# A change to a kernel

A Trainium2 kernel in Tile. Each change is traced through the code before it is run; then its result is given, and at the end why.

## The inputs

From the reference program:

~~~python
D_MODEL = 1024
BATCH = 1
SEQ = 512
DEPTH = 1
N_META = 16
D_MIX = 2 * D_MODEL
D_SSD = D_MIX // 2
SSD_HEAD_DIM = 64
SSD_HEADS = D_SSD // SSD_HEAD_DIM
SSD_GROUPS = 2
SSD_HEADS_PER_GROUP = SSD_HEADS // SSD_GROUPS
SSD_STATE = 128
SSD_CONV = 4
SSD_CHUNK = 256
D_XBC = D_SSD + 2 * SSD_GROUPS * SSD_STATE
D_S5 = D_MIX - D_SSD
S5_GROUP_WIDTH = 16
S5_GROUPS = D_S5 // S5_GROUP_WIDTH
S5_STATE = 64
D_FF = 4 * D_MODEL
D_IN_PROJ = D_SSD + D_XBC + SSD_HEADS + D_S5
NORM_EPS = 1e-5
DT_MIN = 0.001
DT_MAX = 0.1
_first_inputs = first_inputs
_narrow_inputs = first_inputs
DEPTH_2 = 2
CTX_LEN = 256
GRID_W = 64
CONV_DIM = 512
CONV_K = 31
NA_HEADS = 8
HEAD_DIM = 64
NA_DIM = NA_HEADS * HEAD_DIM
NA_KH_MAX = 8
NA_KW = 16
ROPE_THETA = 10000.0
FFN_DIM = 2816
FFN_CONV_K = 3
N_BRANCH = 2
EPS = 1e-6
GLU_END = 2 * CONV_DIM
QKV_END = GLU_END + 3 * NA_DIM
IN_DIM = QKV_END + N_BRANCH * D_MODEL
_drawn_inputs = setup_inputs
def setup_inputs(seed=0):
    out = dict(first_inputs(seed))
    for name, value in second_inputs(seed + 1).items():
        if name != "x":
            out[name + "_2"] = value
    return out
def setup_inputs(seed=0):
    import zlib
    import numpy as np
    out = dict(_drawn_inputs(seed))
    spreads = {}
    factors = {'lam_re': 6.675,
     'ctx_2': 2.748,
     'norm1_g_2': 8.0,
     'conv_dw_b_2': 8.0,
     'conv_ln_g_2': 8.0,
     'conv_ln_b_2': 8.0,
     'na_rpb_2': 8.0,
     'norm2_g_2': 6.392,
     'ffn_dw_b_2': 6.896,
     'final_norm_g_2': 2.837}
    for name, (base, spread) in spreads.items():
        noise = np.random.default_rng([zlib.crc32(name.encode()), seed]).standard_normal(out[name].shape)
        drawn = base * np.exp(spread * noise) if base else spread * noise
        out[name] = jnp.asarray(drawn.astype(out[name].dtype))
    for name, factor in factors.items():
        out[name] = (out[name] * factor).astype(out[name].dtype)
    return out
~~~

## The kernel

This version passes the check below. Parts that the changes do not touch are left out, as marked.

~~~python
from itertools import chain
import numpy as np
import concourse.bacc as bacc
import concourse.bass as bass
import concourse.tile as tile
from concourse import mybir
from concourse.bass_utils import run_bass_kernel_spmd
F32 = mybir.dt.float32
F32R = mybir.dt.float32r
I32 = mybir.dt.int32
AF = mybir.ActivationFunctionType
ALU = mybir.AluOpType
AX = mybir.AxisListType
PSUM = bass.MemoryType.PSUM
DRAM = bass.MemoryType.DRAM
P = 128
META = 16
SEQ = 512
TOK = META + SEQ
HALF = TOK // 2
NCH = TOK // 8
D = 1024
CTX = 256
FFN = 2816
FT = FFN // P
S5U = (0, 2, 4, 6, 1, 3, 5, 7)
CHUNKS = [(0, META)] + [(META + P * i, P) for i in range(4)]
MAGIC = 12582912.0
TWO_PI = 6.283185307179586
def feat(v):
    v = np.asarray(v)
    return np.ascontiguousarray(v.reshape(-1, P).T)
def wpack(w, kt=8, cols=P):
    k, n = w.shape
    return np.ascontiguousarray(
        w.reshape(k // (kt * P), kt, P, n // cols, cols).transpose(0, 3, 2, 1, 4)
    ).reshape(k // (kt * P), n // cols, P, kt * cols)
def wpack_list(w, kts, cols=P):
    out, r = [], 0
    for kt in kts:
        out.append(wpack(w[r * P:(r + kt) * P], kt, cols)[0])
        r += kt
    return out
VEC_FIELDS = [
# ... lines 45 to 51 left out
VEC = {}
# ... lines 53 to 56 left out
NVEC = _o
NVEC1 = VEC["final"][0]
ROWV = {"dt_bias": (0, 16), "a_log": (16, 16), "d_ssd": (32, 16), "log_step": (48, 64),
        "lam_re": (112, 64), "lam_im": (176, 64)}
NROW = 240
CST = {"ident": (0, 128), "tri": (128, 128), "perm": (256, 128), "ones": (384, 128),
       "cidx": (512, 66), "sgn": (578, 1), "kidx": (579, 9)}
NCST = 588
# ... lines 65 to 95 left out
    br, bi, cr, ci = bt(x["b_re"]), bt(x["b_im"]), ct(x["c_re"]), ct(x["c_im"])
# ... lines 97 to 128 left out
BANDS = [0, 8, 24, 32]
KTS = [6, 6, 6, 4]
MTS = [7, 7, 6, 6, 6]
def rope_tables():
    f = np.float32
    inv = f(10000.0) ** (-np.arange(0, 32, 2, dtype=f) / f(32))
    t = np.arange(SEQ)
    ang = [(p.astype(f)[:, None] * inv[None, :]).astype(f) for p in (t // 64, t % 64)]
    cos, sin = np.zeros((P, SEQ), f), np.zeros((P, SEQ), f)
    for p in range(P):
        d = p % 64
        a = ang[d // 32][:, d % 16]
        cos[p] = np.cos(a)
        sin[p] = np.sin(a) * f(-1 if d % 32 < 16 else 1)
    return cos, sin
# ... lines 144 to 157 left out
    return np.stack(out, axis=1)
class Builder:
    AHEAD = 100
    CONV = (600, 300)
    ADALOW, CXCONV = 0, 0
    RAW = 2
    HL = 3
    TABLES = 5
    ADA1 = 12
    PACE = {"ada": 0.55, "mix": 1.1}
    KEEP = 8
    SPLIT = 70
    CV = ((), (0, 1), (2, 3), (), ())
    SC = 0
    UB = (1, 0)
    MB = 0
    GL = (1, 2, 1, 2, 2)
    ORDER = "xPPxSPxSxPSxPxSPSzPSxxPSxzxxSrrzrxdrzrrrre"
    NF = (1, 0)
    SIDE = (1, 2, 2)
    FILL = (2, 2, 2, 2)
    def __init__(self, tc, I, out, tap=None):
        self.tc, self.nc, self.I, self.out = tc, tc.nc, I, out
        self.tapf = tap
        self.count = 0
        self.alt = False
    def tap(self, name, ap):
        if self.tapf:
            self.tapf(self, name, ap)
    def W(self, name, *idx, cols=1024, part=0, tags=None):
# ... lines 188 to 193 left out
        with self.tc.high_priority(offset=self.AHEAD):
            raw = self.wp.tile([P, 1024], F32, tag="raw", name=f"raw{i}", bufs=self.RAW)[:, :cols]
            nc.sync.dma_start(raw, src[:, part * cols:(part + 1) * cols])
        with self.tc.high_priority(offset=self.SPLIT):
            part = lambda k: (
                self.wp.tile([P, 1024], F32R, tag="w" + k, name=f"w{k}{i}", bufs=self.HL)[:, :cols]
# ... lines 200 to 205 left out
    def mm3(self, ps, w, x, first, last):
        mm = self.nc.tensor.matmul
        mm(ps, w[0], x[0], start=first, stop=False)
        mm(ps, w[0], x[1], start=False, stop=False)
        mm(ps, w[1], x[0], start=False, stop=last)
    def gemm(self, w, xs, segs, first=True, last=True, m=P):
        n = len(xs)
        for k in range(n):
            c = slice(k * m, (k + 1) * m)
            for ps, s in segs:
                self.mm3(ps, (w[0][:, c], w[1][:, c]), (xs[k][0][:, s], xs[k][1][:, s]),
                         first and k == 0, last and k == n - 1)
    def a(self, name, dt=F32, cols=TOK, tag="a"):
        if tag == "vp":
            self.alt = not self.alt
            tag = "vb" if self.alt else "p"
        size, bufs = self.tags[tag]
        if tag in ("b4", "s2"):
            return getattr(self, tag)(name, cols)
        return self.ap.tile([P, size], dt, tag=tag, name=name, bufs=bufs)[:, :cols]
    def b4(self, name, cols=1152):
        return self.bp.tile([P, 1152], F32, tag="b4", name=name, bufs=self.B4)[:, :cols]
    def s2(self, name, cols=TOK, dt=F32):
        return self.bp.tile([P, 576], dt, tag="s2", name=name, bufs=self.S2)[:, :cols]
    def gps(self, name):
        return self.gp.tile([P, 512], F32, tag="g", name=name)
    def bank(self, name, i):
        return (self.mps if self.UB[i] else self.gps)(name)
    def mps(self, name):
        return self.mp.tile([P, 512], F32, tag="m", name=name)
    def small(self, name, cols, dt=F32):
        return self.sp.tile([P, self.SM], dt, tag="sm", name=name)[:, :cols]
    def split(self, name, src, scale=None, cols=SEQ, tag="a"):
        nc = self.nc
        if self.tags.get(tag, (SEQ,))[0] >= 2 * cols and cols <= SEQ // 2:
            both = self.a(name, F32R, 2 * cols, tag)
            hi, lo = both[:, :cols], both[:, cols:]
        else:
            hi = self.a(name + "h", F32R, cols, tag)
            lo = self.a(name + "l", F32R, cols, tag)
        if scale is None:
            nc.scalar.copy(hi, src)
            nc.vector.tensor_sub(lo, src, hi.bitcast(F32))
        else:
            nc.scalar.activation(hi, src, AF.Copy, scale=scale)
            nc.vector.scalar_tensor_tensor(lo, src, scale, hi.bitcast(F32),
                                           op0=ALU.mult, op1=ALU.subtract)
        return hi, lo
    def rsqrt(self, name, src, scale, eps):
        V = self.nc.vector
# ... lines 256 to 261 left out
        V.tensor_scalar(t, v.bitcast(I32), 1, None, op0=ALU.logical_shift_right)
# ... lines 263 to 269 left out
    def run(self, steps, fill=lambda: None):
        while True:
            try:
                next(steps)
            except StopIteration as e:
                return e.value
            fill()
    def sumsq(self, *args, **kw):
        self.run(self.sumsq_steps(*args, **kw))
    def sumsq_steps(self, name, xs, n, ps, tag, slices=None, base=0, square=True, scale=None,
# ... lines 280 to 283 left out
        K = len(xs)
# ... lines 285 to 310 left out
        ps, o, base = None, 0, 0
# ... lines 312 to 324 left out
    def C(self, name):
        o, n = CST[name]
        return self.cst[:, o:o + n]
    def vec(self, name, i, n=1):
        o, _ = VEC[name]
        if o < NVEC1:
            return self.vect[:, o + i:o + i + n]
        return self.vect2[:, o - NVEC1 + i:o - NVEC1 + i + n]
    def row(self, name):
        o, n = ROWV[name]
        return self.rowv[:, o:o + n]
    def exp_acc(self, name, x, n):
        V = self.nc.vector
# ... lines 338 to 343 left out
        V.tensor_scalar(k, xc, 1.4426950408889634, MAGIC, op0=ALU.mult, op1=ALU.add)
        V.tensor_scalar(k, k, MAGIC, None, op0=ALU.subtract)
# ... lines 346 to 350 left out
        V.tensor_scalar(ki, k, 127.0, None, op0=ALU.add)
        V.tensor_scalar(ki, ki, 23, None, op0=ALU.logical_shift_left)
        V.scalar_tensor_tensor(p, p, 1.0, ki.bitcast(F32), op0=ALU.add, op1=ALU.mult)
        return p
    def setup(self):
        nc = self.nc
        self.cst = self.kp.tile([P, NCST], F32, name="cst")
        self.vect = self.kp.tile([P, NVEC1], F32, name="vect")
        self.rowv = self.bp.tile([P, NROW], F32, name="rowv")
        self.hT = [self.kp.tile([P, TOK], F32, name=f"hT{k}") for k in range(8)]
# ... lines 361 to 364 left out
        self.vect2 = self.kp.tile([P, NVEC - NVEC1], F32, name="vect2")
# ... lines 366 to 368 left out
    def in_proj(self):
        nc = self.nc
        V, A, T = nc.vector, nc.scalar, nc.tensor
        xs = []
        pss = self.mps("ss1")
# ... lines 374 to 378 left out
        rs = self.bp.tile([P, 8], F32, name="rs1k")
        A.copy(rs[:, :5], y)
        self.rs1 = rs
        rsb = self.bp.tile([P, TOK], F32, name="rsb1")
        self.bcast("rsb1b", [(rs[:, i:i + 1], n) for i, (_, n) in enumerate(CHUNKS)], rsb)
        self.xs, self.rsb = xs, rsb
        hs = [slice(0, HALF), slice(HALF, TOK)]
        self.uD = [self.dp.tile([P, TOK], F32, name=f"uD{m}") for m in range(8)]
        self.yD = [self.dp.tile([P, SEQ], F32, name=f"yD{m}") for m in range(8)]
# ... lines 388 to 403 left out
    def dt_proj(self):
        nc = self.nc
        V, A, T = nc.vector, nc.scalar, nc.tensor
        hs = [slice(0, HALF), slice(HALF, TOK)]
        w = self.W("w_dt", 0, cols=128)
        ps = [self.gps(f"dt_{i}") for i in range(2)]
# ... lines 410 to 424 left out
        A.activation(e, e, AF.Exp, scale=-1.0)
        V.tensor_scalar(z, e, 2.0, None, op0=ALU.add)
# ... lines 427 to 432 left out
        V.scalar_tensor_tensor(q, q, 1.0, z, op0=ALU.add, op1=ALU.mult)
        dt = self.bp.tile([P, 80], F32, name="dt")
        V.tensor_scalar(dt, v, 0.0, None, op0=ALU.max)
        V.scalar_tensor_tensor(dt, q, 2.0, dt, op0=ALU.mult, op1=ALU.add)
        self.dt = dt
    def dt_scan(self):
        nc = self.nc
        V, A, T = nc.vector, nc.scalar, nc.tensor
# ... lines 441 to 443 left out
        dta = self.bp.tile([P, 80], F32, name="dta")
# ... lines 445 to 452 left out
        acs = self.bp.tile([P, 160], F32, name="acs")
        A.copy(acs, pa[:, :160])
        ex = self.bp.tile([P, 240], F32, name="acsx")
# ... lines 456 to 458 left out
        dte = self.bp.tile([P, 80], F32, name="dte")
# ... lines 460 to 463 left out
        at = self.s2("acTs", P)
        A.copy(at[:64], pt[:64, :P])
        self.aD = self.dp.tile([64, P], F32, name="aD")
# ... lines 467 to 470 left out
    def xbc_proj(self, f):
        nc = self.nc
        V, A = nc.vector, nc.scalar
        hs = [slice(0, HALF), slice(HALF, TOK)]
        w = self.W("w_xbc", f)
        ps = [self.gps(f"xbc{f}_{i}") for i in range(2)]
        self.gemm(w, self.xs, [(ps[i][:, :HALF], hs[i]) for i in range(2)])
        xr = self.bp.tile([P, TOK + 3], F32, tag="xr", name=f"xr{f}", bufs=2)
# ... lines 479 to 517 left out
    def ssd_chunk(self, i):
        nc = self.nc
        V, A, T = nc.vector, nc.scalar, nc.tensor
        o, n = CHUNKS[i]
        ident = self.C("ident")
# ... lines 523 to 603 left out
    def ssd_out(self):
        T = self.nc.tensor
# ... lines 606 to 616 left out
    def s5_tables(self):
        nc = self.nc
        V, A = nc.vector, nc.scalar
# ... lines 620 to 628 left out
        V.tensor_scalar(n, n, MAGIC, None, op0=ALU.subtract)
# ... lines 630 to 645 left out
        self.r8 = self.bp.tile([P, 64], F32, name="r8")
        self.mag8 = self.bp.tile([P, 64], F32, name="mag8")
# ... lines 648 to 690 left out
    def sincos(self, f, t, sn, cs):
        V, A = self.nc.vector, self.nc.scalar
        V.tensor_scalar(t, f, MAGIC, MAGIC, op0=ALU.add, op1=ALU.subtract)
        V.tensor_sub(f, f, t)
        A.activation(cs, f, AF.Sin, scale=TWO_PI / 2)
        A.activation(sn, f, AF.Sin, scale=TWO_PI)
        A.activation(cs, cs, AF.Square)
        V.tensor_scalar(cs, cs, -2.0, 1.0, op0=ALU.mult, op1=ALU.add)
    def s5_prepare(self, m):
        nc = self.nc
        V, A, T = nc.vector, nc.scalar, nc.tensor
# ... lines 702 to 706 left out
        X = self.b4(f"X{m}", 1024)
# ... lines 708 to 724 left out
        Y = self.b4(f"Y{m}")
# ... lines 726 to 748 left out
        V.tensor_tensor(d3, d3, self.C("ident")[:16, :16].unsqueeze(1).to_broadcast([16, 8, 16]),
                        op=ALU.mult)
        V.tensor_add(Kt[:16, :, 0:16], Kt[:16, :, 0:16], d3)
        M = self.M5[m % len(self.M5)]
# ... lines 753 to 756 left out
    def s5_scan(self, m, mats):
        nc = self.nc
        V, A, T = nc.vector, nc.scalar, nc.tensor
# ... lines 760 to 767 left out
        U = self.hT[S5U[m]]
        S, R = self.s2(f"S{m}"), t
        hf = [slice(0, HALF), slice(HALF, TOK)]
        for q in range(2):
# ... lines 772 to 776 left out
            A.copy(S[:, hf[q]], ps[:, :HALF])
            pp = self.mps(f"Sp{m}_{q}")
            T.matmul(pp[:, :HALF], self.C("perm"), S[:, hf[q]], start=True, stop=True)
            V.tensor_mul(f[:, hf[q]], pp[:, :HALF], sn[:, hf[q]])
            V.tensor_mul(R[:, hf[q]], S[:, hf[q]], cs[:, hf[q]])
        V.tensor_add(R, R, f)
        m8 = f
        A.copy(v3(m8), self.mag8[:, gs].unsqueeze(2).to_broadcast([P, 8, NCH]))
        nc.gpsimd.memset(v3(m8)[:, :, 0:1], 0.0)
        Z = S
        V.tensor_tensor_scan(Z, m8, R, 0.0, op0=ALU.mult, op1=ALU.add)
        for q in range(2):
            pp = self.mps(f"Zp{m}_{q}")
            T.matmul(pp[:, :HALF], self.C("perm"), Z[:, hf[q]], start=True, stop=True)
            V.tensor_mul(f[:, hf[q]], pp[:, :HALF], sn[:, hf[q]])
            V.tensor_mul(R[:, hf[q]], Z[:, hf[q]], cs[:, hf[q]])
        V.tensor_sub(R, R, f)
        py = self.mps(f"y5{m}")
        for g in range(8):
            T.matmul(py[:, g * 64:(g + 1) * 64], M[:, g, :], U[:, g * NCH + 2:(g + 1) * NCH],
# ... lines 797 to 799 left out
        ye = self.s2(f"ye{m}", 512)
        A.copy(ye, py)
        nc.sync.dma_start(self.yD[m], ye)
    def s5_result(self, m):
        nc = self.nc
        V, A = nc.vector, nc.scalar
# ... lines 806 to 811 left out
        yv = yt.rearrange("p (t c) -> p c t", t=8)
        A.copy(tc8(hi), yv)
        V.tensor_sub(tc8(lo), yv, tc8(hi.bitcast(F32)))
        self.y5.append((hi, lo))
        self.tap(f"y5g{m}", hi.bitcast(F32))
    def glu(self):
        nc = self.nc
        V, A = nc.vector, nc.scalar
        al = slice(0, SEQ)
        v = []
        hb = self.bp.tile([P, 16], F32, name="hb")
        V.tensor_scalar(hb, self.vec("b_glu", 0, 16), 0.5, None, op0=ALU.mult)
        for i in range(8):
            pg = self.gps(f"glug{i}")
            self.gemm(self.W("w_glu", 8 + i), self.y5, [(pg, al)])
            s = self.s2(f"gs{i}", 512)
            A.activation(s, pg, AF.Tanh, scale=0.5, bias=hb[:, 8 + i:9 + i])
            pa = self.gps(f"glua{i}")
            self.gemm(self.W("w_glu", i), self.y5, [(pa, al)])
            vt = self.s2(f"v5{i}", SEQ)
            A.activation(vt, pa, AF.Identity, scale=0.5, bias=hb[:, i:i + 1])
            V.scalar_tensor_tensor(vt, s, 1.0, vt, op0=ALU.add, op1=ALU.mult)
            v.append(vt)
            yield
        pss = self.mps("ssv")
        self.sumsq("sv", v, SEQ, pss, "f")
        rs = self.rsqrt("rsv", pss[:, :4], 1.0 / D, 1e-5)
        self.rsv = self.bcast("rsbv", [(rs[:, i:i + 1], P) for i in range(4)],
                              self.s2("rsvb", SEQ))
# ... lines 841 to 844 left out
    def out_proj(self, half, mix, side):
        V = self.nc.vector
# ... lines 847 to 858 left out
    def mlp(self):
        nc = self.nc
        V, A = nc.vector, nc.scalar
        al = slice(0, SEQ)
        h = [t[:, META:] for t in self.hT]
        xs = [self.split(f"hg{k}", h[k], self.vec("g_mlp", k), tag="h") for k in range(8)]
        pss = self.mps("ssm")
        self.sumsq("sm", h, SEQ, pss, "t", apart=True)
        rs = self.rsqrt("rsm", pss[:, :4], 1.0 / D, 1e-5)
        rsb = self.bcast("rsbm", [(rs[:, i:i + 1], P) for i in range(4)],
                         self.a("rsbm", F32, SEQ, "t"))
        j = 0
        for c, kt in enumerate(MTS):
            hid = []
            for f in range(kt):
                ps = (self.mps if self.MB else self.gps)(f"up{c}_{f}")
                self.gemm(self.W("w_up", j), xs, [(ps, al)])
                j += 1
                r = self.a(f"r{c}_{f}", F32, SEQ, "t")
                V.scalar_tensor_tensor(r, ps, 0.0, rsb, op0=ALU.max, op1=ALU.mult)
                A.activation(r, r, AF.Square)
                hid.append(self.split(f"hd{c}_{f}", r, tag="gt"))
# ... lines 881 to 886 left out
    def ada(self, l, rtag, wtag, jtag, tiles):
        nc = self.nc
        V, A = nc.vector, nc.scalar
        kinds = ("lat", "ctx")
        if (l, "lat") not in self.mod:
            for kind in kinds:
                self.mod[l, kind] = self.kp.tile([P, 48], F32, name=f"mod{l}{kind}")
        H = D // 2
        rows = {}
        for i, kind in enumerate(kinds):
            rows[kind] = []
            for h in range(2):
                r = self.a(f"sc{l}{tiles[0]}{kind}{h}", F32, H, rtag)
                nc.sync.dma_start(r, self.I["cond"][i:i + 1, h * H:(h + 1) * H].to_broadcast([P, H]))
                s = self.a(f"sj{l}{tiles[0]}{kind}{h}", F32, H, jtag)
                A.activation(s, r, AF.Tanh, scale=0.5)
                V.scalar_tensor_tensor(r, s, 1.0, r, op0=ALU.add, op1=ALU.mult)
                rows[kind].append(r)
        for t in tiles:
            live = [k for k in kinds if k == "lat" or l == 0 or t < 16]
            part = self.small(f"ap{l}{t}", 2)
            for h in range(2):
                with self.tc.high_priority(offset=self.AHEAD):
# ... lines 910 to 918 left out
    def ada_end(self, l):
        V = self.nc.vector
# ... lines 921 to 932 left out
    def rms_bcast(self, *args, fill=lambda: None, **kw):
        fill()
        steps = self.rms_steps(*args, **kw)
        next(steps)
        return self.run(steps, fill)
    def rms_steps(self, name, xs, n, eps, dim=D, tag="t", dst=None, apart=False):
        pss = self.mps(name + "ss")
        nt = n // P
        yield from self.sumsq_steps(name, xs, n, pss, tag, apart=apart)
        yield
        rs = self.rsqrt(name + "r", pss[:, :nt], 1.0 / dim, eps)
        return self.bcast(name + "b", [(rs[:, i:i + 1], P) for i in range(nt)], dst)
    def modulated(self, name, l, kind, which, xs, n, rsb, tag, tmp="t", scale=None, out=None):
        V, A = self.nc.vector, self.nc.scalar
# ... lines 947 to 949 left out
        for k in range(8):
            t = self.a(f"{name}t{k}", F32, n, tmp)
            V.tensor_mul(t, xs[k], rsb)
            A.activation(t, t, AF.Identity,
                         scale=(mod[:, sc:sc + 8] if scale is None else scale)[:, k:k + 1],
                         bias=mod[:, sh + k:sh + k + 1])
            if out is None:
                res.append(self.split(f"{name}x{k}", t, cols=n, tag=tag))
# ... lines 958 to 960 left out
    def modnorm(self, name, l, kind, which, xs, sl, tag="h", tmp="t", fill=lambda: None, out=None):
        n = sl.stop - sl.start
        xs = [x[:, sl] for x in xs]
        rsb = self.rms_bcast(name, xs, n, 1e-6, tag=tmp, fill=fill)
        fill()
        return self.modulated(name, l, kind, which, xs, n, rsb, tag, tmp,
                              out=out and [[c[:, sl] for c in o] for o in out])
    def value_proj(self, nm, l, h, nt, dst):
        for c in range(2):
            ps = [self.gps(f"{nm}v{c}_{i}") for i in range((nt + 1) // 2)]
            for kb in range(2):
                w = self.W(f"p_v{l}", kb, c)
                for i in range(nt):
                    pt = ps[i // 2][:, (i % 2) * 256:(i % 2 + 1) * 256]
                    for k in range(4):
                        x = h[kb * 4 + k]
                        wk = (w[0][:, k * 256:(k + 1) * 256], w[1][:, k * 256:(k + 1) * 256])
                        self.mm3(pt, (x[0][:, i * P:(i + 1) * P], x[1][:, i * P:(i + 1) * P]), wk,
                                 kb == 0 and k == 0 and i % 2 == 0, kb == 1 and k == 3 and i % 2 == 1)
            for i in range(nt):
                self.nc.scalar.copy(dst[i][:, c * 256:(c + 1) * 256],
                                    ps[i // 2][:, (i % 2) * 256:(i % 2 + 1) * 256])
    def ctx_kv(self, l, h):
        nm = f"kv{l}"
        for hp in range(4):
            pk = self.gps(f"{nm}k{hp}")
            self.gemm(self.W(f"p_in{l}", 12 + hp), h, [(pk[:, :CTX], slice(0, CTX))])
            self.split_to(self.kc[hp], pk[:, :CTX])
            if hp % 2:
                yield
        self.value_proj(nm, l, h, 2, self.vc)
    def split_to(self, dst, src):
        self.nc.scalar.copy(dst[0], src)
        self.nc.vector.tensor_sub(dst[1], src, dst[0].bitcast(F32))
    def conv_in(self, nm, l, i, h, n, tag="t", utag="u"):
        V, A, G = self.nc.vector, self.nc.scalar, self.nc.gpsimd
# ... lines 997 to 1008 left out
    def conv(self, nm, l, i, u, n, tag):
        V, A = self.nc.vector, self.nc.scalar
        ac = self.a(f"{nm}cv{i}", F32, n, tag)
        A.activation(ac, u[:, 0:n], AF.Identity, scale=self.vec(f"cdw{l}", i),
                     bias=self.vec(f"cdwb{l}", i))
        for k in range(1, 31):
            V.scalar_tensor_tensor(ac, u[:, k:k + n], self.vec(f"cdw{l}", 4 * k + i), ac,
                                   op0=ALU.mult, op1=ALU.add)
        return ac
    def conv_stats(self, nm, acc, n, tmp, rtag):
        V = self.nc.vector
        nt = n // P
        pss = self.mps(nm + "mu")
        yield from self.sumsq_steps(nm + "mu", acc, n, pss, tmp, square=False)
        yield
        mu = self.small(nm + "muc", nt)
        V.tensor_scalar(mu, pss[:, :nt], 1.0 / 512, None, op0=ALU.mult)
        mub = self.bcast(nm + "mub", [(mu[:, i:i + 1], P) for i in range(nt)])
        for k in range(4):
            V.tensor_sub(acc[k], acc[k], mub)
        return (yield from self.rms_steps(nm + "ln", acc, n, 1e-6, 512, tmp,
                                          self.a(nm + "lnr", F32, n, rtag)))
    def conv_norm(self, nm, l, acc, rsb, n, tag, tmp):
        nc = self.nc
        V, A = nc.vector, nc.scalar
        out = []
        for k in range(4):
            t = self.a(f"{nm}cs{k}", F32, n, tmp)
            V.tensor_mul(t, acc[k], rsb)
            th = self.a(f"{nm}ct{k}", F32, n, tmp)
            ends = {"scale": self.vec(f"lng{l}", k), "bias": self.vec(f"lnb{l}", k)}
            A.activation(th, t, AF.Tanh, **ends)
            A.activation(t, t, AF.Identity, **ends)
            V.scalar_tensor_tensor(t, th, 1.0, t, op0=ALU.add, op1=ALU.mult)
            if n < SEQ:
                out.append(self.split(f"{nm}cs{k}", t, cols=n, tag=tag))
            else:
                out.append((self.a(f"{nm}cs{k}h", F32R, n, tag),
                            self.a(f"{nm}cs{k}l", F32R, n, "qk")))
                self.split_to(out[-1], t)
            self.tap(f"cs{nm}{k}", out[-1][0].bitcast(F32))
        return out
    def softmax_pair(self, nm, qs, ks, vs, y, bias=None):
        nc = self.nc
        V, A, T = nc.vector, nc.scalar, nc.tensor
        nk = len(vs)
        n = nk * P
        hs = [slice(64 * hh, 64 * hh + 64) for hh in range(2)]
        pss = [self.mps(f"{nm}s{hh}") for hh in range(2)]
        for a, b in ((0, 0), (0, 1), (1, 0)):
            for hh in range(2):
                k = ks[b](hs[hh])
                out = pss[hh][:, :n]
                if len(k.shape) == 3:
                    out = out.rearrange("p (a b) -> p a b", a=2)
                T.matmul(out, qs[a][hs[hh]], k, start=(a + b == 0), stop=(a == 1))
        ws = []
        for hh in range(2):
            ps = pss[hh]
            mx, sm = self.small(f"{nm}mx{hh}", 1), self.small(f"{nm}sm{hh}", 1)
            if bias is None:
                V.reduce_max(mx, ps[:, :n], axis=AX.X)
            else:
                m0 = self.small(f"{nm}m0{hh}", 1)
                V.reduce_max(m0, ps[:, 256:], axis=AX.X)
                V.tensor_tensor_reduce(ps[:, :256], ps[:, :256], bias[hh], 1.0, m0,
                                       ALU.add, ALU.max, mx)
            V.tensor_scalar(mx, mx, -1.0, None, op0=ALU.mult)
            w = self.a(f"{nm}p{hh}", F32, n, "p")
            A.activation(w, ps[:, :n], AF.Exp, bias=mx, accum_out=sm)
            V.reciprocal(sm, sm)
            V.tensor_scalar(w, w, sm, None, op0=ALU.mult)
            for q in range(nk):
                T.transpose(ps[:, q * P:(q + 1) * P], w[:, q * P:(q + 1) * P], self.C("ident"))
            A.copy(w, ps[:, :n])
            ws.append(w)
        po = pss[0][:, :P]
        for q in range(nk):
            for hh in range(2):
                T.matmul(po[hs[hh]], vs[q][:, hs[hh]], ws[hh][:, q * P:(q + 1) * P],
                         start=(q == 0), stop=(q == nk - 1))
        y(po)
    def ctx_mix(self):
        nc = self.nc
        V, A, T = nc.vector, nc.scalar, nc.tensor
        l, nm, n = 0, "cx", CTX
        al = slice(0, n)
        xs = []
        for k in range(4):
            t = self.a(f"xc{k}", F32, 2 * n, "cv")
            xs += [t[:, :n], t[:, n:]]
        for k in range(8):
# ... lines 1101 to 1112 left out
        for hp in range(4):
            pk = self.gps(f"{nm}k{hp}")
            self.gemm(self.W(f"p_in{l}", 12 + hp), h, [(pk[:, :n], al)])
            self.split_to(self.kc[hp], pk[:, :n])
            pq = self.gps(f"{nm}q{hp}")
            self.gemm(self.W(f"p_in{l}", 8 + hp), h, [(pq[:, :n], al)])
            t = self.a(f"{nm}qt{hp}", F32, n, "b")
            A.activation(t, pq[:, :n], AF.Copy, scale=0.125)
            qq = self.split(f"{nm}q{hp}", t, cols=n, tag="vb")
            yield
            yf = self.a(f"{nm}yf{hp}", F32, n, "b")
            for qt in range(2):
                o = slice(qt * P, (qt + 1) * P)
                self.softmax_pair(
                    f"{nm}{hp}_{qt}", [x[:, o] for x in qq],
                    [lambda s, x=x: x[s, :] for x in self.kc[hp]],
                    [v[:, hp * P:(hp + 1) * P] for v in self.vc],
                    lambda po: A.copy(yf[:, o], po))
                yield
            ys.append(self.split(f"{nm}y{hp}", yf, cols=n, tag="yf"))
        with self.tc.high_priority(offset=-self.CXCONV):
            acc = [self.conv(nm, l, i, us[i], n, "cv") for i in range(4)]
        yield
        rsb = yield from self.conv_stats(nm, acc, n, "b", "u")
        cs = self.conv_norm(nm, l, acc, rsb, n, "cv", "b")
        yield
        ms = []
        for f in range(8):
            sg = self.gates(nm, l, f, h, n, "b")
# ... lines 1142 to 1155 left out
    def gates(self, nm, l, f, h, n, tag, which=(0, 1)):
        out = []
        for b in which:
            pg = self.gps(f"{nm}g{f}_{b}")
            self.gemm(self.W(f"p_in{l}", 20 + 8 * b + f), h, [(pg[:, :n], slice(0, n))])
            s = self.a(f"{nm}gs{f}_{b}", F32, n, tag)
            self.nc.scalar.activation(s, pg[:, :n], AF.Tanh, scale=0.5)
            out.append(s)
        return out
    def merge_half(self, nm, l, f, b, sg, src, n):
        V = self.nc.vector
        w = self.W(f"p_cn{l}", b, f, cols=512)
        pb = self.gps(f"{nm}b{f}_{b}")
        self.gemm(w, src, [(pb[:, :n], slice(0, n))])
        V.scalar_tensor_tensor(sg[b], sg[b], 1.0, pb[:, :n], op0=ALU.add, op1=ALU.mult)
    def merge_end(self, nm, l, f, sg, n, tag):
        self.nc.vector.tensor_add(sg[0], sg[0], sg[1])
        m = self.split(f"{nm}m{f}", sg[0], cols=n, tag=tag)
        self.tap(f"m{nm}{f}", m[0].bitcast(F32))
        return m
    def mix_out(self, nm, l, f, kind, xs, ms, sl, ws=None):
        ws = ws or [self.W(f"p_out{l}", f)]
        ps, x = self.gps(f"{nm}o{f}_{sl.start}")[:, sl], xs[f][:, sl]
        k = 8 // len(ws)
        for i, w in enumerate(ws):
            self.gemm(w, ms[i * k:(i + 1) * k], [(ps, sl)], i == 0, i == len(ws) - 1)
        self.nc.vector.scalar_tensor_tensor(x, ps, self.mod[l, kind][:, 16 + f:17 + f],
                                            x, op0=ALU.mult, op1=ALU.add)
        self.tap(f"xm{nm}{f}", xs[f])
    def lat_mix(self, l, h, after=lambda: None):
        nc = self.nc
        V, A, T = nc.vector, nc.scalar, nc.tensor
        nm, n = f"lat{l}", SEQ
# ... lines 1189 to 1191 left out
        vD = self.dp.tile([SEQ, 512], F32, name=f"vD{l}")
# ... lines 1193 to 1198 left out
        def convs(step):
            for i in self.CV[step]:
                u = self.conv_in(nm, l, i, h, n)
                with self.tc.high_priority(offset=-self.CONV[i // 2]):
                    acc.append(self.conv(nm, l, i, u, n, "cv"))
        convs(0)
        for hp in range(4):
# ... lines 1206 to 1211 left out
            for t, c in zip(kk, self.kc[hp]):
                A.copy(t[:, SEQ:], c.bitcast(F32))
            pq = self.gps(f"{nm}q{hp}")
            self.gemm(self.W(f"p_in{l}", 8 + hp), h, [(pq, al)])
# ... lines 1216 to 1228 left out
            vb = []
            for j in range(2):
                b = self.a(f"{nm}vb{hp}_{j}", F32, 512, "vb")
                for ct in range(4):
                    o = BANDS[ct] * 8 + j * P
                    nc.sync.dma_start(b[:, ct * P:(ct + 1) * P], vD[o:o + P, hp * P:(hp + 1) * P])
                vb.append(b)
            yf = self.a(f"{nm}yf{hp}", F32, n, "yf")
            bias = {}
            for qt in range(4):
                bi = min(qt, 1) if qt < 3 else 2
                for _ in range(self.FILL[qt] if hp == 3 else 0):
                    fill.pop(0)()
                for hh in range(2):
                    if (hh, bi) not in bias:
                        bias[hh, bi] = self.a(f"{nm}bi{2 * hp + hh}{bi}", F32, 256, "b")
                        nc.sync.dma_start(bias[hh, bi], self.I[f"rpb{l}"][2 * hp + hh, bi])
                o = slice(qt * P, (qt + 1) * P)
                self.softmax_pair(
                    f"{nm}{hp}_{qt}", [x[:, o] for x in qq],
                    [lambda s, x=x: self.two_runs(x[s, :], BANDS[qt] * 8, SEQ, 256) for x in kk],
                    [b[:, o] for b in vb] + [v[:, hp * P:(hp + 1) * P] for v in self.vc],
                    lambda po: A.copy(yf.rearrange("p (r t c) -> p t r c", r=8, t=4)[:, qt],
                                      po.rearrange("p (r c) -> p r c", c=16)),
                    [bias[hh, bi] for hh in range(2)])
            yfs.append(yf)
            convs(hp + 1)
        for step in fill:
            step()
        ys = [(self.a(f"{nm}y{hp}h", F32R, n, "vb"), self.a(f"{nm}y{hp}l", F32R, n, "qk"))
              for hp in range(4)]
        for hp in range(4):
            self.split_to(ys[hp], yfs[hp])
        ms = []
# ... lines 1263 to 1266 left out
    def two_runs(self, x, at, to, n):
        v = x[:, at:at + n]
        return bass.AP(v.tensor, v.offset, (v.ap[0], (to - at, 2), (1, n)))
    def rope(self, name, ps, scale, dst):
        V, A = self.nc.vector, self.nc.scalar
        x, sw = self.a(name + "x", F32, SEQ, "t"), self.a(name + "s", F32, SEQ, "t")
        if scale is None:
            A.copy(x, ps)
        else:
            A.activation(x, ps, AF.Copy, scale=scale)
        V.stream_shuffle(sw, x, mask=[(i + 16) % 32 for i in range(32)])
# ... lines 1278 to 1280 left out
        if scale is None:
            p = lambda t: t.rearrange("p (c r) -> p r c", r=8)
            i = x.rearrange("p (r c) -> p r c", r=8)
            V.tensor_add(x, x, sw)
            A.copy(p(hi), i)
            V.tensor_sub(p(lo), i, p(hi.bitcast(F32)))
        else:
# ... lines 1288 to 1290 left out
            for t in range(4):
                A.copy(o(hi)[:, t], i[:, t])
                V.tensor_sub(o(lo)[:, t], i[:, t], o(hi.bitcast(F32))[:, t])
    def ffn(self, l, segs, ends, after, side=None, before=None):
        nc = self.nc
        V, A = nc.vector, nc.scalar
        hs = [s[4] for s in segs]
        ws, us, open_ = {}, {}, {}
        def up(i, j, b, half=False):
            kind, xs, n, tags = segs[i][:4]
            t, nm = FT * b + j, f"{kind}{l}f"
            if t not in ws:
                ws[t] = self.W(f"p_up{l}", t)
            wv = lambda k: self.vec(f"fdw{l}", 2 * FT * k + t)
            if half:
                open_[t] = self.bank(f"{nm}u{t}", i)
                sl = slice(0, n // 2)
                self.gemm(ws[t], hs[i], [(open_[t][:, sl], sl)], last=False)
                return
            ps = open_.get(t)
            if ps is None:
                ps = self.bank(f"{nm}u{t}", i)
                self.gemm(ws[t], hs[i], [(ps[:, :n], slice(0, n))])
            else:
                sl = slice(n // 2, n)
                self.gemm(ws[t], hs[i], [(ps[:, sl], sl)], first=False)
            u = self.a(f"{nm}c{t}", F32, n, tags["t"])
            A.activation(u, ps[:, :n], AF.Identity, scale=wv(1), bias=self.vec(f"fdwb{l}", t))
            V.scalar_tensor_tensor(u[:, 1:], ps[:, :n - 1], wv(0), u[:, 1:],
                                   op0=ALU.mult, op1=ALU.add)
# ... lines 1321 to 1326 left out
        for i, (kind, xs, n, tags, given) in enumerate(segs):
            if given is None:
                hs[i] = self.modnorm(f"{kind}{l}f", l, kind, 2, xs, slice(0, n), tags["h"],
                                     tags["t"], lambda: ahead and up(*ahead.pop(0)))
        segs = [s[:4] for s in segs]
# ... lines 1332 to 1335 left out
        for c, kt in enumerate(KTS):
# ... lines 1337 to 1349 left out
            def down(f, parts, w=None):
                w = w or self.W(f"p_dn{l}_{c}", f, cols=kt * P)
                for i, sl in parts:
                    kind, xs, n, _ = segs[i]
                    x = xs[f][:, sl]
                    ps = self.gps(f"{kind}{l}d{c}_{f}_{sl.start}")[:, sl]
                    self.gemm(w, hid[i], [(ps, sl)])
                    V.scalar_tensor_tensor(x, ps, self.mod[l, kind][:, 40 + f:41 + f],
                                           x, op0=ALU.mult, op1=ALU.add)
# ... lines 1359 to 1363 left out
            else:
                ws = [side is None and f >= self.NF[l] and self.W(
                    f"p_dn{l}_{c}", f, cols=kt * P, tags={"hi": "qk", "lo": ("vb", "yf")[f // 4]})
                    for f in range(8)]
                for f in range(8):
                    down(f, ends[:2 if f < self.NF[l] else 1], ws[f])
                rest = (down(f, [ends[1]], ws[f]) for f in range(self.NF[l], 8))
                after(lambda: next(rest, None))
                for _ in rest:
                    pass
            j0 += kt
    def first_norms(self, x, fill):
        V, A = self.nc.vector, self.nc.scalar
        ps, ps2 = self.mps("fin1"), self.mps("fin1g")
        fill()
        self.sumsq("fin1", x, SEQ, ps, "t")
        self.sumsq("fin1g", x, SEQ, ps2, "t", scale="g_final")
        fill()
        fill()
        g = self.small("fin1c", 8)
        V.tensor_mul(g, self.mod[0, "lat"][:, 8:16], self.vec("g_final", 0, 8))
        rs = self.rsqrt("fin1r", ps[:, :4], 1.0 / D, 1e-5)
        v = self.small("fin1v", 4)
        V.tensor_mul(v, ps2[:, :4], rs)
        V.tensor_mul(v, v, rs)
# ... lines 1389 to 1393 left out
        rsb = self.bcast("fin1b", [(rs[:, i:i + 1], P) for i in range(4)],
                         self.a("fin1b", F32, SEQ, "yf"))
        def scale():
            for k in range(8):
                V.scalar_tensor_tensor(x[k], x[k], self.vec("g_final", k), rsb,
                                       op0=ALU.mult, op1=ALU.mult)
                self.tap(f"x1{k}", x[k])
        return h, scale
    def last_norm(self, x, sl, fill=lambda: None):
        V, A = self.nc.vector, self.nc.scalar
        n = sl.stop - sl.start
        rsb = self.rms_bcast(f"fin2{sl.start}", [t[:, sl] for t in x], n, 1e-6, fill=fill, apart=True)
        fill()
        for k in range(0, 8, 2):
            t = self.a(f"fin2o{k}{sl.start}", F32, 2 * n, "t").rearrange("p (k n) -> p k n", k=2)
            for i in range(2):
                V.scalar_tensor_tensor(t[:, i], x[k + i][:, sl], self.vec("final", k + i), rsb,
                                       op0=ALU.mult, op1=ALU.mult)
            self.nc.sync.dma_start(self.out[k:k + 2, :, sl].rearrange("k p n -> p k n"), t)
    def setup2(self):
        nc = self.nc
        self.cos = self.cxp.tile([P, SEQ], F32, name="cos")
        self.sin = self.cxp.tile([P, SEQ], F32, name="sin")
# ... lines 1417 to 1422 left out
        self.kc = [[self.cxp.tile([P, CTX], F32R, name=f"kc{hp}{c}") for c in "hl"]
                   for hp in range(4)]
        self.vc = [self.cxp.tile([P, 512], F32, name=f"vc{i}") for i in range(2)]
        self.xcD = self.dp.tile([8, P, CTX], F32, name="xcD")
    def ctx_stream(self):
        nc = self.nc
        for _ in self.ada(0, "yf", "cv", "t", range(self.ADA1, 40)):
            yield "ada"
        self.ada_end(0)
        for last in self.ctx_mix():
            yield last or "mix"
    def second_block(self, side):
# ... lines 1435 to 1449 left out
        for f in range(8):
            self.mix_out("lat0", 0, f, "lat", x, ms, al)
        side = chain(self.ada(0, "yf", "u", "t", range(40, 48)),
                     self.ada(1, "yf", "u", "t", range(48)))
        lat, ctx = {"h": "h", "t": "t", "hid": "gt"}, {"h": "qk", "t": "b", "hid": "vp"}
        kv = []
        def ctx_end(fill):
            for _ in side:
                pass
            self.ada_end(1)
            kv.append(self.ctx_kv(1, self.modnorm(
                "c1", 1, "ctx", 1, xc, slice(0, CTX), "qk", "b", fill)))
# ... lines 1462 to 1466 left out
        ms = self.lat_mix(1, h)
        ws = []
        for f in range(8):
            ws.append(None if f < 2 else [self.W(
                "p_out1", f, cols=512, part=i, tags={"hi": t, "lo": u}) for i, (t, u) in enumerate(
                    ((("qk", "vb"), ("qk", "vb")) if f < 4 else
                     (("qk", "yf"), ("qk", "yf")) if f < 6 else (("p", "p"), ("cv", "cv"))))])
            self.mix_out("lat1", 1, f, "lat", x, ms, al if f < 2 else fst, ws[f])
        rest = (self.mix_out("lat1", 1, f, "lat", x, ms, snd, ws[f]) for f in range(2, 8))
        h = [[self.a(f"lat1fx{k}{c}", F32R, SEQ, "h") for c in "hl"] for k in range(8)]
        self.modnorm("lat1fa", 1, "lat", 2, x, fst, fill=lambda: next(rest, None), out=h)
# ... lines 1478 to 1483 left out
    def build(self, upto="all"):
        tc = self.tc
        from contextlib import ExitStack
        with ExitStack() as st:
            self.kp = st.enter_context(tc.tile_pool(name="kp", bufs=1))
            self.wp = st.enter_context(tc.tile_pool(name="wp", bufs=3))
            self.dp = st.enter_context(tc.tile_pool(name="dp", bufs=1, space=DRAM))
# ... lines 1491 to 1494 left out
            with tc.tile_pool(name="gp", bufs=4, space=PSUM) as self.gp, \
                    tc.tile_pool(name="sp", bufs=12) as self.sp, \
                    tc.tile_pool(name="mp", bufs=4, space=PSUM) as self.mp, \
                    tc.tile_pool(name="ap", bufs=1) as self.ap, \
                    tc.tile_pool(name="bp", bufs=1) as self.bp:
# ... lines 1500 to 1540 left out
            self.cxp = st.enter_context(tc.tile_pool(name="cxp", bufs=1))
# ... lines 1542 to 1545 left out
            with tc.tile_pool(name="gp2", bufs=3, space=PSUM) as self.gp, \
                    tc.tile_pool(name="sp2", bufs=16) as self.sp, \
                    tc.tile_pool(name="mp2", bufs=5, space=PSUM) as self.mp, \
                    tc.tile_pool(name="ap2", bufs=1) as self.ap:
# ... lines 1550 to 1559 left out
def kernel(**inputs):
    nc = bacc.Bacc("TRN2", target_bir_lowering=False, num_devices=1)
    arrays = pack_inputs(inputs)
    ins = {k: nc.dram_tensor(f"in_{k}", v.shape, F32, kind="ExternalInput").ap()
           for k, v in arrays.items()}
    out = nc.dram_tensor("out_x", (8, P, SEQ), F32, kind="ExternalOutput").ap()
    with tile.TileContext(nc) as tc:
        Builder(tc, ins, out).build()
    r = run_bass_kernel_spmd(nc, [{f"in_{k}": v for k, v in arrays.items()}], core_ids=[0])
    got = r.results[0]["out_x"]
    return np.ascontiguousarray(got.reshape(D, SEQ).T)[None]
~~~

## The check

Each version is built for the chip and then run in the instruction-level simulator with its race detector on. The run must end, and the outputs must be finite and agree with the reference within bounds. A version can fail by a data race, a semaphore race, a deadlock, NaN or inf, wrong values, a read of memory that it has not written, or a refusal by the build. The simulator fills memory that was never written with NaN and refuses most reads of bytes that still belong to an earlier tile. Tile gives a tile its slot at its first write; tiles of one tag take their slots in the order in which the code first writes them, while other ready work may be reordered; a deadlock over slots is found when the kernel is built.

## Change 1, to the kernel above

~~~diff
--- before.py
+++ after.py
@@ -1048,7 +1048,7 @@
                 self.split_to(out[-1], t)
             self.tap(f"cs{nm}{k}", out[-1][0].bitcast(F32))
         return out
-    def softmax_pair(self, nm, qs, ks, vs, y, bias=None):
+    def softmax_pair(self, nm, qs, ks, vs, y, sm, bias=None):
         nc = self.nc
         V, A, T = nc.vector, nc.scalar, nc.tensor
         nk = len(vs)
@@ -1062,22 +1062,22 @@
                 if len(k.shape) == 3:
                     out = out.rearrange("p (a b) -> p a b", a=2)
                 T.matmul(out, qs[a][hs[hh]], k, start=(a + b == 0), stop=(a == 1))
-        ws = []
+        mx = self.small(f"{nm}mx", 2)
         for hh in range(2):
-            ps = pss[hh]
-            mx, sm = self.small(f"{nm}mx{hh}", 1), self.small(f"{nm}sm{hh}", 1)
+            ps, m = pss[hh], mx[:, hh:hh + 1]
             if bias is None:
-                V.reduce_max(mx, ps[:, :n], axis=AX.X)
+                V.reduce_max(m, ps[:, :n], axis=AX.X)
             else:
                 m0 = self.small(f"{nm}m0{hh}", 1)
                 V.reduce_max(m0, ps[:, 256:], axis=AX.X)
                 V.tensor_tensor_reduce(ps[:, :256], ps[:, :256], bias[hh], 1.0, m0,
-                                       ALU.add, ALU.max, mx)
-            V.tensor_scalar(mx, mx, -1.0, None, op0=ALU.mult)
+                                       ALU.add, ALU.max, m)
+        V.tensor_scalar(mx, mx, -1.0, None, op0=ALU.mult)
+        ws = []
+        for hh in range(2):
+            ps = pss[hh]
             w = self.a(f"{nm}p{hh}", F32, n, "p")
-            A.activation(w, ps[:, :n], AF.Exp, bias=mx, accum_out=sm)
-            V.reciprocal(sm, sm)
-            V.tensor_scalar(w, w, sm, None, op0=ALU.mult)
+            A.activation(w, ps[:, :n], AF.Exp, bias=mx[:, hh:hh + 1], accum_out=sm[:, hh:hh + 1])
             for q in range(nk):
                 T.transpose(ps[:, q * P:(q + 1) * P], w[:, q * P:(q + 1) * P], self.C("ident"))
             A.copy(w, ps[:, :n])
@@ -1088,6 +1088,15 @@
                 T.matmul(po[hs[hh]], vs[q][:, hs[hh]], ws[hh][:, q * P:(q + 1) * P],
                          start=(q == 0), stop=(q == nk - 1))
         y(po)
+    def softmax_end(self, nm, yf, sm, nt, tag, view):
+        V, A, T = self.nc.vector, self.nc.scalar, self.nc.tensor
+        V.reciprocal(sm, sm)
+        r = self.a(nm + "r", F32, nt * P, tag)
+        A.copy(r.rearrange("p (s d) -> p s d", d=64), sm.unsqueeze(2).to_broadcast([P, 2 * nt, 64]))
+        pr = self.mps(nm + "r")[:, :nt * P]
+        for t in range(nt):
+            T.transpose(view(pr, t), r[:, t * P:(t + 1) * P], self.C("ident"))
+        V.tensor_tensor(yf, yf, pr, op=ALU.mult)
     def ctx_mix(self):
         nc = self.nc
         V, A, T = nc.vector, nc.scalar, nc.tensor
@@ -1121,14 +1130,16 @@
             qq = self.split(f"{nm}q{hp}", t, cols=n, tag="vb")
             yield
             yf = self.a(f"{nm}yf{hp}", F32, n, "b")
+            sm = self.small(f"{nm}sm{hp}", 4)
             for qt in range(2):
                 o = slice(qt * P, (qt + 1) * P)
                 self.softmax_pair(
                     f"{nm}{hp}_{qt}", [x[:, o] for x in qq],
                     [lambda s, x=x: x[s, :] for x in self.kc[hp]],
                     [v[:, hp * P:(hp + 1) * P] for v in self.vc],
-                    lambda po: A.copy(yf[:, o], po))
+                    lambda po: A.copy(yf[:, o], po), sm[:, 2 * qt:2 * qt + 2])
                 yield
+            self.softmax_end(f"{nm}{hp}", yf, sm, 2, "b", lambda t, i: t[:, i * P:(i + 1) * P])
             ys.append(self.split(f"{nm}y{hp}", yf, cols=n, tag="yf"))
         with self.tc.high_priority(offset=-self.CXCONV):
             acc = [self.conv(nm, l, i, us[i], n, "cv") for i in range(4)]
@@ -1235,6 +1246,8 @@
                 vb.append(b)
             yf = self.a(f"{nm}yf{hp}", F32, n, "yf")
             bias = {}
+            sm = self.small(f"{nm}sm{hp}", 8)
+            turn = lambda t, i: t.rearrange("p (r t c) -> p t r c", r=8, t=4)[:, i]
             for qt in range(4):
                 bi = min(qt, 1) if qt < 3 else 2
                 for _ in range(self.FILL[qt] if hp == 3 else 0):
@@ -1248,9 +1261,9 @@
                     f"{nm}{hp}_{qt}", [x[:, o] for x in qq],
                     [lambda s, x=x: self.two_runs(x[s, :], BANDS[qt] * 8, SEQ, 256) for x in kk],
                     [b[:, o] for b in vb] + [v[:, hp * P:(hp + 1) * P] for v in self.vc],
-                    lambda po: A.copy(yf.rearrange("p (r t c) -> p t r c", r=8, t=4)[:, qt],
-                                      po.rearrange("p (r c) -> p r c", c=16)),
-                    [bias[hh, bi] for hh in range(2)])
+                    lambda po: A.copy(turn(yf, qt), po.rearrange("p (r c) -> p r c", c=16)),
+                    sm[:, 2 * qt:2 * qt + 2], [bias[hh, bi] for hh in range(2)])
+            self.softmax_end(f"{nm}{hp}", yf, sm, 4, "t", turn)
             yfs.append(yf)
             convs(hp + 1)
         for step in fill:
~~~

### Trace

1. Hunks in order.
 - (a) `softmax_pair` gains a parameter `sm` before `bias`.
 - (b) The two [P,1] `mx` tiles become one [P,2] `mx` of tag "sm". One negation covers both columns, the exponentials move to a second loop, and `accum_out` goes to a caller's column. The reciprocal and the scaling of `w` (tag "p") go.
 - (c) A new `softmax_end` adds a reciprocal, a broadcast copy into a tile `r` (tag "b" or "t"), `nt` transposes into a bank of tag "m", and a multiply of `yf`.
 - (d) `ctx_mix` adds `sm` with 4 columns and a call with nt=2 and tag "b".
 - (e) `lat_mix` adds `sm` with 8 columns and the view `turn`.
 - (f) `lat_mix` passes slices of `sm` and calls `softmax_end` with nt=4 and tag "t".

2. Signature. The ctx call passes `lambda po: A.copy(yf[:, o], po), sm[:, 2 * qt:2 * qt + 2]`, so `bias` stays None. The lat call passes `sm[:, 2 * qt:2 * qt + 2], [bias[hh, bi] for hh in range(2)]`. The positions are y, sm, bias in both, which matches. `y` is invoked inside the call, so its late-bound `o` and `qt` are the current ones.

3. Maximum. Is a column of `mx` read unwritten by `V.tensor_scalar(mx, mx, -1.0, ...)`? Trip hh=0 writes `mx[:, 0:1]` and hh=1 writes `mx[:, 1:2]`. With a bias, `m0` is written first and `tensor_tensor_reduce` then writes `m`. Both columns exist before the negation, and the exponential takes `bias=mx[:, hh:hh + 1]`, a [P,1] operand. Each column is negated once. The first-write order with a bias is m0_0, mx, m0_1. At the first write of m0_1 only the short-lived m0_0 and mx of this pair are held before it, so no cycle forms among them.

4. Sums. Does `accum_out` add onto unwritten bytes? The removed `sm` was also a fresh tile with no memset, and its accumulator output alone supplied the sum, so the output overwrites. The ctx loop writes columns 0:2 for qt=0 and 2:4 for qt=1, 4 in all. The lat loop writes 0:2, 2:4, 4:6 and 6:8, 8 in all. Every column that the reciprocal reads is written. For width, `first_norms` makes `self.small("fin1c", 8)` and multiplies into it from 8 columns, so `SM` is at least 8.

5. Moved waits. The removed Vector scaling stood between the exponential and the transposes. `T.transpose(ps[...], w[...])` now reads `w` straight from ScalarE, and the transposes overwrite the scores in `ps`, which the exponential read. Tile tracks both, the read of `w` after its write and the write of `ps` after its read. The transposed weights are copied back over `w` by `A.copy(w, ps[:, :n])`, after the transposes that read it. Then `po = pss[0][:, :P]` is overwritten after the copy out of `ps`. Ordered as accesses.

6. Arithmetic. `w` holds exp(s - max), at most 1, and a row sum is at least about 1, so there is no overflow and no division by zero. The product `po[64hh + d, q]` is linear in the weights, so dividing by the row sum later is equivalent. In `r`, index s = 2t+hh covers columns 64s to 64s+63, so block t holds at column 64hh+d the value 1/sm[q, 2t+hh]. Transposed, partition 64hh+d, column q. That is the factor which `po` needs.

7. Column order. In ctx, `yf[:, o]` is plain and the view is `t[:, i * P:(i + 1) * P]`. In lat, q=16r+c of tile t goes to column 64r+16t+c of `yf` through `turn(yf, qt)`, and `turn(pr, t)` places the factor in the same column. For t=3, r=7, c=15 that is 448+48+15=511, inside 512. The four views tile the bank without gap, so the multiply reads only written PSUM.

8. Operand legality. `A.copy` broadcasts `sm.unsqueeze(2).to_broadcast([P, 2 * nt, 64])` into [P,4,64] = 256 or [P,8,64] = 512 columns; the shapes agree. `V.tensor_tensor(yf, yf, pr)` has one PSUM input and one SBUF input; the Trainium skill's PSUM page limits a VectorE instruction to one PSUM tensor input. `pr` spans 512 fp32, exactly one 2 KiB bank.

9. Transpose output. In lat, `T.transpose(view(pr, t), ...)` has a [P,8,16] output against a [P,128] source and a [P,128] identity. Could it be refused? The element counts agree: 8·16=128. An fp32 element fills a word, so the skill's two-slot trouble with 2-byte transposes is absent; a non-contiguous PSUM pattern costs speed. A concern remains: `softmax_pair` reshapes `out` when `k` has three dims, which may be for a builder shape test or only for symmetry. No printed line states such a test, so this stays an open risk and no finding.

10. Start flags in the new bank. Four transposes each may clear the bank's bits, but clearing leaves data alone and nothing accumulates there. The same holds for the transposes of `w` into one `ps`. The multiply waits for all four.

11. Slots of tag "sm". The lat `sm` lives from pair 0 to `softmax_end`. After its first write come 3 tiles in each of pairs 1 to 3, 9 in all, in a pool of 16. At hp=3 `conv_stats` takes a few more before the pairs (`muc` and the like; partly left out). Those are consumed without `sm`, and slots come from a free pool, so one long holder blocks nothing. In ctx `sm` spans one yield; the other stream's small tiles do not wait on it.

12. Slots of "b" and "t". In ctx `yf` and `r` are live together in "b"; `conv_norm` holds `t` and `th` together in "b", so at least two exist, and `qt{hp}` is freed by its split. In lat `r` takes "t" of size 512, after rope's two tiles are done. Fill steps at hp=3 could hold "t" tiles; their list and the buffer counts are left out, so no cycle can be shown. Banks of "m": two pair banks and `pr`, of five.

13. Names. `self.a(nm + "r")` and `self.mps(nm + "r")` share a name. Does the builder refuse it? `ctx_mix` already has `self.gps(f"{nm}q{hp}")` beside `self.split(f"{nm}q{hp}", ...)`, which takes that very name for a single tile if the tag is wide enough, and `conv_norm` names `t` and the split's `both` alike: "cv" holds 2·256 columns, as `xc{k}` shows. That settles it.

14. Consumers. `self.split(f"{nm}y{hp}", yf, ...)` in ctx and `self.split_to(ys[hp], yfs[hp])` in lat come after `softmax_end`, so the scaled `yf` is what both read.

15. Weighing. Values, coverage and layout close. The riskiest new access is the strided transpose into `turn(pr, t)`: step 7 closes its coverage, and a shape refusal is only possible. Second is a slot cycle in "t" at hp=3, also only possible. The forecast is that the version passes.

Verdict before the run: it passes the check (chance of passing: 75 in 100).

### Result

The version passed the check. It also gave the right result on a Trainium2 chip.

## Why change 1 passed

A near version was refused by the build:

~~~text
AssertionError: tensor_tensor: in0 and in1 cannot both be in PSUM; an instruction reads at most one non-scalar input from PSUM (copy one to SBUF first)
  line 1437, in ctx_stream: for last in self.ctx_mix():
  line 1129, in ctx_mix: self.softmax_pair(
  line 1093, in softmax_pair: y(po, pr)
  line 1133, in <lambda>: lambda po, pr: V.tensor_tensor(yf[:, o], po, pr, op=ALU.mult))
~~~

From that version to this one (the hunks that bear on the fault; 4 others are left out):

~~~diff
--- before.py
+++ after.py
@@ -1083,13 +1083,19 @@
             A.copy(w, ps[:, :n])
             ws.append(w)
-        V.reciprocal(sm, sm)
-        po, pr = pss[0][:, :P], pss[1][:, :P]
-        for hh in range(2):
-            T.transpose(pr[hs[hh]], sm[:, hh:hh + 1].to_broadcast([P, 64]), self.C("ident"))
+        po = pss[0][:, :P]
         for q in range(nk):
             for hh in range(2):
                 T.matmul(po[hs[hh]], vs[q][:, hs[hh]], ws[hh][:, q * P:(q + 1) * P],
                          start=(q == 0), stop=(q == nk - 1))
-        y(po, pr)
+        y(po)
+    def softmax_end(self, nm, yf, sm, nt, tag, view):
+        V, A, T = self.nc.vector, self.nc.scalar, self.nc.tensor
+        V.reciprocal(sm, sm)
+        r = self.a(nm + "r", F32, nt * P, tag)
+        A.copy(r.rearrange("p (s d) -> p s d", d=64), sm.unsqueeze(2).to_broadcast([P, 2 * nt, 64]))
+        pr = self.mps(nm + "r")[:, :nt * P]
+        for t in range(nt):
+            T.transpose(view(pr, t), r[:, t * P:(t + 1) * P], self.C("ident"))
+        V.tensor_tensor(yf, yf, pr, op=ALU.mult)
     def ctx_mix(self):
         nc = self.nc
@@ -1131,6 +1138,7 @@
                     [lambda s, x=x: x[s, :] for x in self.kc[hp]],
                     [v[:, hp * P:(hp + 1) * P] for v in self.vc],
-                    lambda po, pr: V.tensor_tensor(yf[:, o], po, pr, op=ALU.mult))
+                    lambda po: A.copy(yf[:, o], po), sm[:, 2 * qt:2 * qt + 2])
                 yield
+            self.softmax_end(f"{nm}{hp}", yf, sm, 2, "b", lambda t, i: t[:, i * P:(i + 1) * P])
             ys.append(self.split(f"{nm}y{hp}", yf, cols=n, tag="yf"))
         with self.tc.high_priority(offset=-self.CXCONV):
@@ -1252,9 +1262,7 @@
                     [lambda s, x=x: self.two_runs(x[s, :], BANDS[qt] * 8, SEQ, 256) for x in kk],
                     [b[:, o] for b in vb] + [v[:, hp * P:(hp + 1) * P] for v in self.vc],
-                    lambda po, pr: V.tensor_tensor(
-                        yf.rearrange("p (r t c) -> p t r c", r=8, t=4)[:, qt],
-                        po.rearrange("p (r c) -> p r c", c=16),
-                        pr.rearrange("p (r c) -> p r c", c=16), op=ALU.mult),
-                    [bias[hh, bi] for hh in range(2)])
+                    lambda po: A.copy(turn(yf, qt), po.rearrange("p (r c) -> p r c", c=16)),
+                    sm[:, 2 * qt:2 * qt + 2], [bias[hh, bi] for hh in range(2)])
+            self.softmax_end(f"{nm}{hp}", yf, sm, 4, "t", turn)
             yfs.append(yf)
             convs(hp + 1)
~~~

The easiest place to break was the final multiply. The row sums reach the values only after a TensorE transpose, and that lands in PSUM, where the attention product `po` also sits. The near version multiplied the two directly: `V.tensor_tensor(yf[:, o], po, pr, op=ALU.mult)`, with `po, pr = pss[0][:, :P], pss[1][:, :P]`. The build refused it: "in0 and in1 cannot both be in PSUM". The Trainium skill's PSUM page has the same rule: a VectorE instruction takes at most one tensor input from PSUM, and a second is read as zeros on trn2.

In this version `lambda po: A.copy(yf[:, o], po)` first moves the product to SBUF on ScalarE. Then `V.tensor_tensor(yf, yf, pr, op=ALU.mult)` reads `yf` from SBUF and only `pr` from PSUM.

Postponing the division is sound, because each column of `po` is linear in the weights of its query. The factor meets its value: block t of `r` holds 1/sm for columns 2t and 2t+1, 64 columns each, and `turn` places both `po` and the transposed factor at column 64r+16t+c. Every column of `sm` is written by an `accum_out` before `V.reciprocal(sm, sm)`.

The trace in hindsight. Step 8 decided it: one PSUM input, one SBUF input. Steps 6 and 7 close the arithmetic and the column order; recounted, 448+48+15=511 and 8·16=128 hold. One detail is false: step 11 says that in ctx `sm` spans one yield, but it is first written in the pair of qt=0 and read after the loop, so it spans the two yields of both trips; the slot argument does not rest on that count. Step 9 left open whether a [P,8,16] transpose output is accepted; the pass settles that it is here. Step 12 rested on left-out buffer counts and the left-out fill list; the pass settles that no slot cycle arises. Step 11 also leaned on left-out lines, and step 5 on Tile tracking the moved dependencies.

To carry over. When a normalisation is moved behind a matmul and its factor is brought in by a TensorE transpose, check that the VectorE multiply reads at most one of the two from PSUM, and that the factor is laid out by the same view as the values.
